# A change to a kernel

A Trainium2 kernel in Tile. Each change is traced through the code before it is run; then its result is given, and at the end why.

## The inputs

From the reference program:

~~~python
D_MODEL = 1024
BATCH = 1
SEQ = 2048
DEPTH = 1
DEC_BATCH = 8
DEC_SEQ = 1
PAST_LEN = 16384
PAGE_SIZE = 128
D_MIX = D_MODEL
D_A = D_MIX // 2
N_HEADS_A = 8
HEAD_DIM_A = D_A // N_HEADS_A
CHUNK = 128
N_HEADS_B = 8
QK_NOPE_DIM = 64
QK_ROPE_DIM = 32
V_HEAD_DIM = 64
D_B = N_HEADS_B * V_HEAD_DIM
Q_RANK = 384
KV_RANK = 256
D_IN = 2 * D_A + Q_RANK + KV_RANK + QK_ROPE_DIM
D_FF = 2816
CONV_W = 3
ROPE_THETA = 10000.0
EPS = 1e-6
Q_BLOCK = 128
ATTN_SCALE = (QK_NOPE_DIM + QK_ROPE_DIM) ** -0.5
kernel_name = 'hybrid_gmlp_mla_convffn_step'
_first_inputs = setup_inputs
_narrow_inputs = setup_inputs
~~~

The reference program's inputs, by name, type and shape:

~~~text
x_prompt: float32 [1, 2048, 1024]
x_sample: float32 [8, 1, 1024]
cache_kv_latent: float32 [1, 1280, 128, 256]
cache_k_rope: float32 [1, 1280, 128, 32]
state_ffn_conv: float32 [1, 8, 2, 5632]
page_table: int32 [8, 128]
g_mix: float32 [1, 1024]
w_in: float32 [1, 1024, 1696]
g_sgu: float32 [1, 512]
w_spatial: float32 [1, 8, 128, 128]
b_spatial: float32 [1, 8, 128]
g_q: float32 [1, 384]
w_uq: float32 [1, 384, 8, 96]
g_kv: float32 [1, 256]
w_uk: float32 [1, 256, 8, 64]
w_uv: float32 [1, 256, 8, 64]
g_out_a: float32 [1, 512]
g_out_b: float32 [1, 512]
w_out: float32 [1, 1024, 1024]
g_ffn: float32 [1, 1024]
w_up: float32 [1, 1024, 5632]
w_conv: float32 [1, 3, 5632]
b_conv: float32 [1, 5632]
w_down: float32 [1, 2816, 1024]
g_final: float32 [1024]
~~~

## The kernel

This version passes the check below. Parts that the changes do not touch are left out, as marked.

~~~python
from contextlib import ExitStack
import numpy as np
import concourse.bass as bass
import concourse.tile as tile
from concourse import mybir
F32 = mybir.dt.float32
F32R = mybir.dt.float32r
I32 = mybir.dt.int32
AF = mybir.ActivationFunctionType
ALU = mybir.AluOpType
AX = mybir.AxisListType
SPE = mybir.EngineType.SP
D = 1024
SEQ = 2048
# ... lines 15 to 21 left out
FF = 2816
NF = FF // 128
# ... lines 24 to 27 left out
NEG = -1.0e30
# ... lines 29 to 34 left out
TA = 7
# ... lines 36 to 39 left out
T4, T5, T6 = 5, 3, 6
G_MIX, G_Q, G_KV, G_OUT, G_FFN, G_FIN, W_CONV, B_CONV, B_SP = 0, 8, 11, 13, 21, 29, 37, 169, 213
N_GAIN = 221
SWAP = [(i + RD // 2) % RD for i in range(RD)]
def build(tc, A):
    nc = tc.nc
    pe, dve, act, pool = nc.tensor, nc.vector, nc.scalar, nc.gpsimd
    PSUM, DRAM = bass.MemoryType.PSUM, bass.MemoryType.DRAM
    def f(ap):
        return ap.bitcast(F32)
# ... lines 50 to 56 left out
    def mkpool(stack, name, bufs, space=None):
        kw = {} if space is None else {"space": space}
        return stack.enter_context(tc.tile_pool(name=name, bufs=bufs, reuse_waits="tile", **kw))
# ... lines 60 to 67 left out
    def copy(out, in_):
        act.activation(out, in_, AF.Copy)
    top = ExitStack()
    const = top.enter_context(tc.tile_pool(name="const", bufs=1))
# ... lines 72 to 86 left out
    epst = const.tile([128, 1], F32, name="epst")
# ... lines 88 to 91 left out
    def g(base, k):
        return gn[:, base + k:base + k + 1]
# ... lines 94 to 100 left out
    def split_to(hi, lo, src, lo_eng=None):
        copy(hi, src)
        (lo_eng or dve).tensor_sub(lo, src, f(hi))
# ... lines 104 to 107 left out
        act.activation(out, ps, AF.Sqrt, scale=1.0 / n, bias=epst[:, 0:1])
        dve.reciprocal(out, out)
    kv = mkpool(top, "kv", 1)
    def kslot(shape, name, dt=F32):
        return kv.tile(shape, dt, tag="k", bufs=6, name=name)
    def qslot(shape, name, dt=F32):
        return kv.tile(shape, dt, tag="q", bufs=2, name=name)
# ... lines 115 to 128 left out
    with ExitStack() as B:
        wp = mkpool(B, "b_w", 1)
        sb = mkpool(B, "b_s", 2)
# ... lines 132 to 134 left out
        CB = 256
# ... lines 136 to 234 left out
        def samples_q():
# ... lines 236 to 245 left out
            hs = hsx
# ... lines 247 to 263 left out
                t = sb.tile([NS, 512], F32, tag="t1", bufs=1, name="s_t")
# ... lines 265 to 302 left out
            qn = sb.tile([NS, 512], F32, tag="s1", name="s_qn")
# ... lines 304 to 307 left out
            qr = sb.tile([NS, 2, H, RD], F32, tag="s1", name="s_qr")
# ... lines 309 to 337 left out
        def s2(c):
# ... lines 339 to 356 left out
            def rope():
                p1 = pair(wq, 3, 4, cqh, cql)
                t1 = sb.tile([128, 2, CB], F32, tag="t1", bufs=1, name="t1")
                dve.tensor_mul(t1, p1, cs[:, 0, :].unsqueeze(1).to_broadcast([128, 2, CB]))
                t2 = sb.tile([128, 2, CB], F32, tag="t2", bufs=1, name="t2")
# ... lines 362 to 393 left out
        def take(it, n=1):
            for _ in range(n):
                if next(it, 0) == 0:
                    return
# ... lines 398 to 526 left out
    st = {"wait": 0.0, "done": False, "pool": mkpool(smp, "s_pg", SL), "slots": SL, "per": PA}
    def sample_stream():
# ... lines 529 to 534 left out
        pos = {"page": 0, "stage": 0}
        held = {"n": 0}
        def slot(shape, name):
            return st["pool"].tile(shape, F32, tag="pg", bufs=st["slots"], name=name)
        def plan():
# ... lines 540 to 544 left out
            if pos["page"] == NPG:
                pos["page"], pos["stage"] = 0, pos["stage"] + 1
# ... lines 547 to 551 left out
        def load_wx():
            k = 8 - left.pop()
# ... lines 554 to 556 left out
        def pump():
            while held["n"] < st["slots"]:
                if not pending:
# ... lines 560 to 563 left out
                    pending.extend((u, queue[-1][1], b) for b in range(4))
                (s, kind, p0, n), got, b = pending.pop(0)
# ... lines 566 to 580 left out
        def units(s, kind):
            done = 0
            while done < NPG:
# ... lines 584 to 587 left out
                (s_, kind_, p0, n), cts = queue.pop(0)
                assert (s_, kind_) == (s, kind) and len(cts) == 4
# ... lines 590 to 603 left out
        for s in range(2):
# ... lines 605 to 610 left out
            for unit in units(s, 0):
# ... lines 612 to 616 left out
                ps = sps.tile([128, 512], F32, tag="sc", name="sc")
                for m in range(9):
                    for b in range(4):
                        bb = 4 * s + b
                        o = ps[32 * b:32 * b + 32, 0:N]
# ... lines 622 to 627 left out
                dve.tensor_scalar(out=S[:, p0 * 32:p0 * 32 + N], in0=ps[:, 0:N], scalar1=1.0, scalar2=tops[:, j - 1:j] if j else NEG,
                                  op0=ALU.mult, op1=ALU.max, accum_out=tops[:, j:j + 1])
# ... lines 630 to 632 left out
            ps = sps.tile([128, 512], F32, tag="sc", name="scn")
            for b in range(4):
                bb = 4 * s + b
                o = ps[32 * b:32 * b + 32, 0:1]
# ... lines 637 to 642 left out
            for b in range(4):
                dve.tensor_copy(S[32 * b:32 * b + 8, 4096:4097], ps[32 * b:32 * b + 8, 0:1])
# ... lines 645 to 660 left out
            act.activation(nm, p2[:, 0:1], AF.Copy, scale=-SCALE)
            lsums = sc_p.tile([128, 8], F32, tag="lss", bufs=1, name="lsums")
            for j in range(8):
                e = S[:, j * 512:j * 512 + 512 + (j == 7)]
                act.activation(e, e, AF.Exp, scale=SCALE, bias=nm[:, 0:1], accum_out=lsums[:, j:j + 1])
                yield 1500
            lsum = sc_p.tile([128, 1], F32, tag="ls", name="ls")
            dve.tensor_reduce(lsum, lsums, AX.X, ALU.add)
            yield 8000
            p2 = yield from over_g(lsum, ALU.add)
# ... lines 671 to 684 left out
            def turned(p0):
# ... lines 686 to 688 left out
                copy(pT, pp[:, 0:128])
# ... lines 690 to 715 left out
            for b in range(4):
                dve.tensor_scalar(out=ol[32 * b:32 * b + 8, :], in0=po[32 * b:32 * b + 8, 0:256],
                                  scalar1=rd[32 * b:32 * b + 8, 0:1], scalar2=None, op0=ALU.mult)
# ... lines 719 to 723 left out
            copy(olT.rearrange("p a b h -> p (a b h)"), pp[:, 0:256])
# ... lines 725 to 731 left out
            copy(o_all[:, :, 4 * s:4 * s + 4], pp[0:64, 0:32].rearrange("p (h b) -> p h b", h=H))
# ... lines 733 to 740 left out
        dve.tensor_reduce(ss, sq.rearrange("p k t -> p t k"), AX.X, ALU.add)
# ... lines 742 to 744 left out
        dve.tensor_scalar(out=ss, in0=pp[:, 0:NS], scalar1=1.0 / DA, scalar2=EPS, op0=ALU.mult, op1=ALU.add)
        pool.tensor_tensor(out=ss, in0=ss, in1=mhalf[:, 0:1].to_broadcast([128, NS]), op=ALU.pow)
        for k in range(4):
            dve.scalar_tensor_tensor(out=mixs[:, 4 + k, :], in0=ob[:, k, :], scalar=g(G_OUT, 4 + k), in1=ss, op0=ALU.mult, op1=ALU.mult)
        yield 4000
        pp = [sps.tile([128, 512], F32, tag="sc", name="xo"), spo.tile([128, 512], F32, tag="po", name="xo1")]
        for k in range(8):
            w = wx.pop(0)
# ... lines 753 to 767 left out
        aq.dma_start(out=r2_sp[:, SEQ:TOK].rearrange("a t -> t a"), in_=ss)
# ... lines 769 to 773 left out
        copy(a, p)
        aq.dma_start(out=x2_sp[:, SEQ:TOK].rearrange("(k p) t -> p k t", p=128), in_=a)
    stream = sample_stream()
    def step():
        try:
            return next(stream)
# ... lines 780 to 795 left out
    def load_k(h, r):
        kt[h, r] = t = kslot([96, 2, 512], "k", F32R)
        cs = slice(r * 512, r * 512 + 512)
# ... lines 799 to 802 left out
    def load_q(ui):
# ... lines 804 to 809 left out
        cs = slice(c * 512, c * 512 + 512)
# ... lines 811 to 814 left out
    with ExitStack() as Ax:
        wp = mkpool(Ax, "a_w", 1)
        sb = mkpool(Ax, "a_s", 2)
        pm = mkpool(Ax, "a_pm", 3, PSUM)
        pg = mkpool(Ax, "a_pq", 2, PSUM)
# ... lines 820 to 826 left out
        def tile_h(i):
            t, = XA.pop(i)
            hh = sb.tile([128, 8, 128], F32R, tag="hh", name="hh")
            hl = sb.tile([128, 8, 128], F32R, tag="hl", name="hl")
            split_to(hh, hl, t)
            HA[i] = (hh, hl)
        def split_wa(n, k, raw):
            for a in range(2):
                hi, lo = (wa[i][n][k + a] for i in range(2))
                act.activation(hi, raw[:, a, :], AF.Copy, scale=g(G_MIX, k + a))
                dve.scalar_tensor_tensor(out=lo, in0=raw[:, a, :], scalar=g(G_MIX, k + a), in1=f(hi), op0=ALU.mult, op1=ALU.subtract)
        load_rc(0)
        load_rc(1)
        load_xa(1, sb.tile([128, 8, 128], F32, tag="wr", name="xa"))
# ... lines 841 to 849 left out
        def load_ws():
# ... lines 851 to 854 left out
            split_to(ws[0], ws[1], raw)
        lws = load_ws()
        next(lws)
        def rms1(src, n, parts, sqt, eng=dve):
            ss = sb.tile([128, 1], F32, tag="ss", bufs=4, name="ss")
            act.activation(sqt, src, AF.Square, accum_out=ss[0:parts, :])
# ... lines 861 to 871 left out
        def samples_a():
# ... lines 873 to 877 left out
            v = act_in(1, sb.tile([NS, 512], F32, tag="gv", name="sv"))
            t = sb.tile([NS, 512], F32, tag="gv", name="st")
            r = rms1(v, 512, NS, sq_tile()[0:NS, :], pool)
            yield
            act.activation(v, v, AF.Copy, scale=r)
# ... lines 883 to 891 left out
            act.activation(u, u, AF.Copy, scale=r)
# ... lines 893 to 895 left out
        def gate(c, us, vh, vl):
            mix = sb.tile([128, 2, 512], F32, tag="wr", name="mix")
            for h4 in range(2):
                p = pg.tile([128, 4, 2, 64], F32, tag="g", name="gp")
                for i in range(4):
                    h = h4 * 4 + i
                    hd = slice(h * 64, h * 64 + 64)
                    mm3(p[:, i], [(ws[0][:, h, :], ws[1][:, h, :], vh[:, :, hd], vl[:, :, hd])])
                for i in range(4):
                    h = h4 * 4 + i
                    hd = slice(h * 64, h * 64 + 64)
                    dve.scalar_tensor_tensor(out=mix[:, :, hd], in0=p[:, i], scalar=g(B_SP, h), in1=us[:, :, hd], op0=ALU.add, op1=ALU.mult)
            for tt in range(2):
                r = rms1(mix[:, tt, :], 512, 128, sq_tile())
                dve.scalar_tensor_tensor(out=mix[:, tt, :], in0=mix[:, tt, :], scalar=r, in1=gs[:, 1, :], op0=ALU.mult, op1=ALU.mult)
            return mix
        def finish(c, mix):
            todo = []
            for tt in range(2):
# ... lines 915 to 918 left out
                copy(a, p)
# ... lines 920 to 925 left out
        for i in range(16):
            c, tt = divmod(i, 2)
            hh, hl = HA.pop(i)
            if i == 15:
                for it in (load_k(0, 0), load_q(0), load_k(0, 1), load_q(1)):
                    for _ in it:
# ... lines 932 to 937 left out
            if i == 1:
                next(lws, 0)
# ... lines 940 to 943 left out
            for j in (0, 1) if i == 0 else (i,) if i > 1 else ():
                p = pm.tile([128, 512], F32, tag="mm", name="pu")
                proj_a(p, *(HA[1] if j == 1 else (hh, hl)), 0)
                act.activation(us[:, j % 2, :], p, AF.Gelu, scale=RC[j][:, 0:1])
            p = pm.tile([128, 512], F32, tag="mm", name="pv")
            proj_a(p, hh, hl, 1)
            gv = sb.tile([128, 512], F32, tag="gv", name="gv")
            act.activation(gv, p, AF.Gelu, scale=RC[i][:, 0:1])
            r = rms1(gv, 512, 128, sq_tile())
            dve.scalar_tensor_tensor(out=gv, in0=gv, scalar=r, in1=gs[:, 0, :], op0=ALU.mult, op1=ALU.mult)
            split_to(vh[:, tt, :], vl[:, tt, :], gv, pool)
# ... lines 955 to 962 left out
            if i == 15:
# ... lines 964 to 966 left out
                next(su)
        mixed = (7, gate(*done))
        next(su)
        next(su)
# ... lines 971 to 974 left out
        next(su, 0)
    Wo = ExitStack()
    w0 = mkpool(Wo, "o_w0", 1)
    WO_AHEAD = 3
# ... lines 979 to 985 left out
    def load_o(ci):
        cols = slice(ci * CP, ci * CP + CP)
# ... lines 988 to 999 left out
    def split_a(ci, eng):
        hi, lo = MA[ci]
        copy(hi, f(lo))
# ... lines 1003 to 1012 left out
    def norm_scale(ci, rp, R):
# ... lines 1014 to 1016 left out
        for k in range(4):
            dve.scalar_tensor_tensor(out=o[:, k, :], in0=o[:, k, :], scalar=g(G_OUT, 4 + k), in1=R, op0=ALU.mult, op1=ALU.mult)
    def norm_split(ci, tiles, eng):
        o, rd = OR.pop(ci)
        MB[ci] = tiles
        copy(tiles[0], o)
# ... lines 1023 to 1025 left out
    with ExitStack() as At:
        sb = mkpool(At, "t_s", 2)
        psS = mkpool(At, "t_pS", 2, PSUM)
        psT = mkpool(At, "t_pT", 2, PSUM)
        psO = mkpool(At, "t_pO", 2, PSUM)
# ... lines 1031 to 1036 left out
        dve.tensor_scalar(out=mask[:, 384:512], in0=mask[:, 384:512], scalar1=NEG, scalar2=None, op0=ALU.mult)
# ... lines 1038 to 1048 left out
        def load_wo_ahead():
            for k in range(WO_AHEAD):
# ... lines 1051 to 1054 left out
                split_to(wo[0][k], wo[1][k], raw, pool)
# ... lines 1056 to 1058 left out
        def load_some(n):
            while n and jobs:
                if next(jobs[0], 0) == 0:
                    jobs.pop(0)
                else:
                    n -= 1
        def load_next(fn, h, rs):
            if h < H:
                jobs.extend(fn(h, r) for r in rs)
        def scores(ui, h, c, qb, r):
# ... lines 1069 to 1074 left out
            qs = slice(qb * 128, qb * 128 + 128)
# ... lines 1076 to 1080 left out
            init = d["mx"][:, qb, r - 1:r] if r else NEG
            if r < c:
                dve.tensor_scalar(out=s, in0=p, scalar1=1.0, scalar2=init, op0=ALU.mult, op1=ALU.max, accum_out=m)
            else:
                dve.tensor_tensor_reduce(out=s[:, 0:n], in0=p[:, 0:n], in1=mask[:, 512 - n:512], scale=1.0, scalar=init,
                                         op0=ALU.add, op1=ALU.max, accum_out=m)
                pool.tensor_scalar(out=d["nm"][:, qb:qb + 1], in0=m, scalar1=-SCALE, scalar2=None, op0=ALU.mult)
            d["S"][qb, r] = s
            fill(n * 3 / 2.4)
        def expo(ui, h, c, qb, r):
# ... lines 1091 to 1093 left out
            act.activation(s, s, AF.Exp, scale=SCALE, bias=d["nm"][:, qb:qb + 1], accum_out=d["ls"][:, qb, r:r + 1])
# ... lines 1095 to 1097 left out
        def tran(ui, h, c, kb, spare):
            d = U[ui]
            q0, o, n = span(c, kb)
            ks = slice(kb % 4 * 128, kb % 4 * 128 + 128)
# ... lines 1102 to 1106 left out
            split_to(ph[:, 0:n], pl[:, 0:n], p[:, 0:n])
            d["p", kb] = ph, pl
        def prod(ui, h, c, kb):
            d = U[ui]
            q0, o, n = span(c, kb)
            ph, pl = d.pop(("p", kb))
            if kb == 0:
                d["O"] = psO.tile([128, 512], F32, tag="o", name="o")
            v = vt[h, kb // 4][:, kb % 4, :]
            mm(d["O"][:, o:512], v, ph[:, 0:n], kb == 0, False)
            mm(d["O"][:, o:512], v, pl[:, 0:n], False, kb == 4 * c + 3)
            fill(n * 4 / 2.4)
        def out(ui):
            d = U.pop(ui)
# ... lines 1121 to 1123 left out
            copy(t, O[64:128, :])
            dve.tensor_add(t, t, O[0:64, :])
            dve.tensor_reduce(den[:, c, 4 * h:4 * h + 4], d["ls"][:, :, 0:c + 1], AX.X, ALU.add)
# ... lines 1127 to 1134 left out
        def first_norm(ci):
# ... lines 1136 to 1147 left out
            act.activation(R, rp[:, 0:CP], AF.Sqrt, scale=1.0 / DA, bias=epst[:, 0:1])
# ... lines 1149 to 1152 left out
            for k in range(4):
                dve.scalar_tensor_tensor(out=o[:, k, :], in0=o[:, k, :], scalar=g(G_OUT, 4 + k), in1=R, op0=ALU.mult, op1=ALU.mult)
                yield
            OR.pop(ci)
            MB[ci] = hi, lo = [qslot([128, 4, CP], f"mb{i}", F32R) for i in range(2)]
            for k in range(4):
                copy(hi[:, k, :], o[:, k, :])
# ... lines 1160 to 1163 left out
        jobs.extend(load_v(0, r) for r in range(4))
        load_some(99)
        for i in range(NT + DONE + int(DN)):
            if 0 <= i - PROD < NT:
                prod(*keys[i - PROD])
# ... lines 1169 to 1174 left out
            if 0 <= i - 2 < NT:
                ui, h, c, qb, r = rows[i - 2]
                if qb == 3 and r == c:
# ... lines 1178 to 1181 left out
                    elif c:
# ... lines 1183 to 1196 left out
            if i == 14:
                p = psT.tile([128, 512], F32, tag="t", name="spt")
                u = SU.pop()
                for k in range(4):
                    pe.transpose(p[:, k * NS:(k + 1) * NS], u[:, k * 128:(k + 1) * 128], ident[0:NS, 0:NS])
                copy(mixs[:, 0:4, :], p[:, 0:32].rearrange("p (k t) -> p k t", k=4))
            if i in (NT + 1, NT + 2, NT + 3):
                load_wo(WO_AHEAD + i - NT - 1)
            if i == NT + int(T0):
                load_o(seq[0])
            if i == NT + 10:
                load_a(seq[0], (w0.tile([128, 4, CP], F32R, tag="raw", bufs=1, name="ma0"), kslot([128, 4, CP], "ma1", F32R)))
            if i == NT + 20:
                split_a(seq[0], pool)
            if i >= NT + int(T1):
                next(chores, 0)
# ... lines 1213 to 1219 stand in the diff
    GATE, VAL, TMP, wts, later, dlater = {}, {}, {}, {}, [], []
    at = {"g": 0, "v": 0, "w": 0, "dl": 0, "ds": 0}
    def load_g():
        q = at["g"]
        at["g"] += 1
        if q < NU:
            GATE[q] = qslot([128, 8, 128], "graw")
            (sp if q else gq).dma_start(out=GATE[q], in_=A["w_up"][q % NF, 0])
    def load_v():
# ... lines 1229 to 1233 left out
            return
        q, a = divmod(at["v"], 2)
        at["v"] += 1
        if q < NU:
            VAL[2 * q + a] = t = sb.tile([128, 4, 128], F32, tag="vr", bufs=3, name="vraw")
            sp.dma_start(out=t, in_=A["w_up"][q % NF, 1, :, 4 * a:4 * a + 4, :])
    def form(src):
# ... lines 1241 to 1246 stand in the diff
        at["w"] += 1
        if q == NU:
            at["w"] = i
# ... lines 1250 to 1272 stand in the diff
                later.append(load_v)
        if j == 6:
            if q:
                later.append(load_v)
            else:
                later.append(load_g)
    def load_d():
        i = at["dl"]
        at["dl"] += 1
        if i < 4 * NU // 2:
            p, m = divmod(i, 4)
            fi = 2 * p % NF
            DR[i] = t = sb.tile([128, 2, 2, 128], F32, tag="dr", bufs=2, name="draw")
            sp.dma_start(out=t.rearrange("p j m n -> p j (m n)"),
                         in_=A["w_down"][fi * 128:(fi + 2) * 128, m * 256:m * 256 + 256].rearrange("(j p) n -> p j n", p=128))
    def split_d():
        i = at["ds"]
        at["ds"] += 1
        if i < 4 * NU // 2:
            if i % (2 * NF) == 2 * NF - 2 or i == 4 * NU // 2 - 1:
                w = kslot([128, 2, 2, 2, 128], "wd", F32R)
                hi, lo = w[:, 0], w[:, 1]
            else:
                hi, lo = (sb.tile([128, 2, 2, 128], F32R, tag=t, name=t) for t in ("wdh", "wdl"))
            split_to(hi, lo, DR.pop(i), pool)
            wts["d", i] = hi, lo
            dlater.append(load_d)
# ... lines 1300 to 1306 left out
    with ExitStack() as Po:
        wp = mkpool(Po, "o_w", 1)
        sb = mkpool(Po, "o_s", 2)
        pm = mkpool(Po, "o_pm", 4, PSUM)
        pg = mkpool(Po, "o_pg", 2, PSUM)
        for i in range(2):
            wo[i].extend(wp.tile([128, 1024], F32R, name=f"wo{i}_{k}") for k in range(WO_AHEAD, 8))
        def split_wo(k):
            split_to(wo[0][k], wo[1][k], raws.pop(k))
# ... lines 1316 to 1328 left out
        def gemm(p, ci, m, ks):
            ms = slice(m * 128, m * 128 + 128)
# ... lines 1331 to 1360 left out
        def tail(ci):
            cols = slice(ci * CP, ci * CP + CP)
            gq.dma_start(out=x2_cols(ci), in_=XT.pop(ci))
            yield
            rp = pg.tile([128, 512], F32, tag="g", name="rp2")
            mm(rp[:, 0:CP], ones, ACC.pop(ci), True, True)
# ... lines 1367 to 1377 left out
        ps = [pm.tile([128, 512], F32, tag="mm", name="op0") for m in range(4)]
        for k in range(8):
            if 1 < k < 8 - WO_AHEAD:
                split_wo(k + WO_AHEAD)
            for m in range(4):
                gemm(ps[m], seq[0], m, [k])
        denom(len(units) - 1, pg.tile([128, 512], F32, tag="g", name="dT"))
        for m in range(4):
            evac(ps[m], seq[0], m)
        for j, ci in enumerate(seq):
            for m in range(8):
# ... lines 1389 to 1392 left out
                if m == 1 and j > 0:
                    done = tail(seq[j - 1])
                    next(done)
# ... lines 1396 to 1408 left out
                if m in (2, 3) and j > 0:
                    next(done)
                if m == 4 and 0 < j < 7:
                    load_x(seq[j + 1])
                if m == int(T4) and j < 7:
                    split_a(seq[j + 1], pool)
                    norm_j(j + 1)
                    if j < 6:
                        load_o(seq[j + 2])
    Wo.close()
    st["per"] = PF
    with ExitStack() as Fx:
        one = mkpool(Fx, "f_1", 1)
        sb = mkpool(Fx, "f_s", 2)
        pu = mkpool(Fx, "f_pu", 1, PSUM)
        pd = mkpool(Fx, "f_pd", 2, PSUM)
        halo = one.tile([128, 2 * NF, 2], F32, name="halo")
        def ends(b):
            hm = BL[b][1]
            return (0, hm), (hm, hm)
        def parts(b):
            return ends(b) if b == NB - 1 else ((0, 512),)
        slots, held = [f"h{i}" for i in range(14)], {}
        def load_h2(b):
            c0, hm = BL[b]
            H, raws = {}, {}
            old = held.copy()
            held.clear()
            h2[b] = H
            def src(k0, nk, h):
                return x2_sp[k0 * 128:(k0 + nk) * 128, c0 + h * hm:c0 + h * hm + hm].rearrange("(k p) t -> p k t", p=128)
            def new(n, dt):
                tag = slots.pop(0)
                return sb.tile([128, 4, 260], dt, tag=tag, bufs=1, name=n), tag
            def raw(n, k=slice(0, 4)):
                if n not in raws:
                    raws[n] = new("r" + n, F32)
                return raws[n][0][:, k, 0:hm]
            def b22(k):
                return xs[k // 2][:, k % 2]
            def load_r():
                R = sb.tile([128, 520], F32, tag="R", bufs=1, name="R")
                gq.dma_start(out=R[:, 0:2 * hm], in_=r2_sp[0, c0:c0 + 2 * hm].partition_broadcast(128))
                return R
            def scale(out, x, k, h):
                dve.scalar_tensor_tensor(out=out, in0=x, scalar=g(G_FFN, k), in1=R[:, h * hm:h * hm + hm], op0=ALU.mult, op1=ALU.mult)
            def whole(n):
                return [(slice(0, 4), raw(n))] if n != "B22" else [(slice(2 * i, 2 * i + 2), xs[i]) for i in range(2)]
            def hi(n):
                pair = [new(n + "h", F32R), new(n + "l", F32R)]
                H[n], held[n] = [t for t, _ in pair], [t for _, t in pair]
                for ks, x in whole(n):
                    act.activation(H[n][0][:, ks, 0:hm], x, AF.Copy)
            def lo(n, eng):
                for ks, x in whole(n):
                    eng.tensor_sub(H[n][1][:, ks, 0:hm], x, f(H[n][0][:, ks, 0:hm]))
                if n != "B22":
                    slots.append(raws.pop(n)[1])
            def free(n):
                slots.extend(old[n])
# ... lines 1469 to 1474 left out
            def temps():
                t = [sb.tile([128, 520], F32, tag=t, bufs=3, name="xk") for t in ("gh", "gl")]
                return [t[:, 0:2 * hm].rearrange("p (k t) -> p k t", k=2) for t in t]
            if b == 0:
# ... lines 1479 to 1483 left out
                for k in range(4):
                    scale(raw("B11", k), x[k][:, 0:hm], k, 0)
                    scale(raw("T3", k), x[k][:, hm:2 * hm], k, 1)
# ... lines 1487 to 1491 left out
                for k in range(4):
                    scale(b22(k), x[4 + k][:, hm:2 * hm], 4 + k, 1)
                sub("T2", "B22", "T1", dve)
                hi("T2")
                for k in range(4):
                    scale(raw("B21", k), x[4 + k][:, 0:hm], 4 + k, 0)
# ... lines 1498 to 1505 left out
            sp.dma_start(out=raw("B11"), in_=src(0, 4, 0))
# ... lines 1507 to 1511 left out
            sp.dma_start(out=raw("B21"), in_=src(4, 4, 0))
            yield
            free("T3")
            sp.dma_start(out=raw("T3"), in_=src(0, 4, 1))
            yield
            free("T1")
            for k in range(4):
                scale(raw("B11", k), raw("B11", k), k, 0)
# ... lines 1520 to 1522 left out
            for i in range(2):
                sp.dma_start(out=xs[i], in_=src(4 + 2 * i, 2, 1))
            for k in range(4):
                scale(raw("B21", k), raw("B21", k), 4 + k, 0)
            yield
            free("B22")
            for k in range(4):
                scale(raw("T3", k), raw("T3", k), k, 1)
# ... lines 1531 to 1534 left out
            for k in range(4):
                scale(b22(k), b22(k), 4 + k, 1)
# ... lines 1537 to 1558 left out
            lo("B22", pool)
            yield
        def load_y(b):
            c0, hm = BL[b]
            for m in range(8):
                m = (m + 4 * (b == 0)) % 8
                t = sb.tile([128, 520], F32, tag=f"y{m}", bufs=1, name=f"y{m}")
                (gq if b == 0 and m > 3 else sp).dma_start(out=t[:, 0:2 * hm], in_=x2_sp[m * 128:(m + 1) * 128, c0:c0 + 2 * hm])
# ... lines 1567 to 1598 stand in the diff
                    y = Y[b][m][:, o:o + nn]
                    dve.tensor_add(y, y, p[:, 0:nn])
                    fill(6 * nn / 2.4)
                if m % 2:
                    dlater.append(split_d)
# ... lines 1604 to 1617 stand in the diff
                m = i % 8
# ... lines 1619 to 1624 stand in the diff
                dve.tensor_add(y, y, ps.pop(m))
                sp.dma_start(out=x3_sp[m * 128:(m + 1) * 128, BL[b][0]:BL[b][0] + 512], in_=y)
                if m % 2 and m != 5:
                    split_d()
                    while dlater:
                        dlater.pop(0)()
                yield
        def late():
# ... lines 1633 to 1637 left out
            for o in range(0, 1536, 512):
                cols = slice(o, o + 512)
# ... lines 1640 to 1655 left out
                act.activation(acc, p, AF.Sqrt, scale=1.0 / D, bias=epst[:, 0:1])
# ... lines 1657 to 1660 left out
                for m in range(8):
                    dve.scalar_tensor_tensor(out=t, in0=t, scalar=g(G_FIN, m), in1=acc, op0=ALU.mult, op1=ALU.mult)
# ... lines 1663 to 1666 left out
                    yield
        def last_pieces(gts):
            b = NB - 1
            acc = sb.tile([128, 260], F32, tag="c0", bufs=2, name="facc")
            acc2 = sb.tile([128, 520], F32, tag="gh", bufs=3, name="facc2")
            ACC[:] = [acc, acc2]
            todo = [(o, nn, m) for o, nn in ends(b) for m in range(8)]
            ps, sqs, late = {}, [], []
# ... lines 1675 to 1686 stand in the diff
                    y = Y[b][m][:, o:o + nn]
                    acc = ACC[0][:, 0:nn]
                    dve.tensor_add(y, y, ps.pop(i - LAG)[:, 0:nn])
                    if o:
                        sq = wide("fsq")
                        act.activation(sq[:, 0:nn], y, AF.Square)
                        sqs.append(sq)
                        if m == 0:
# ... lines 1695 to 1700 left out
                    elif m == 0:
                        act.activation(acc, y, AF.Square)
                    elif m % 2:
                        if m > 3:
                            dve.tensor_add(acc2[:, 0:nn], acc2[:, 0:nn], late.pop()[:, 0:nn])
# ... lines 1706 to 1709 left out
                        elif m > 1:
# ... lines 1711 to 1716 left out
        def root(h):
            o, nn = ends(NB - 1)[h]
            if h == 0:
                t = sb.tile([128, 520], F32, tag="gl", bufs=3, name="fR")
                for i, (a, n) in enumerate(ends(NB - 1)):
# ... lines 1722 to 1725 left out
            else:
                p = SQ.pop()
            R = FR[h]
            act.activation(R, p[:, 0:nn], AF.Sqrt, scale=1.0 / D, bias=epst[:, 0:1])
# ... lines 1730 to 1734 left out
        def scale(h, m, eng, q):
            o, nn = ends(NB - 1)[h]
            c0 = BL[NB - 1][0] + o
            y = Y[NB - 1][m][:, o:o + nn]
            if eng is pool:
                pool.tensor_mul(y, y, FR[h])
                act.activation(y, y, AF.Copy, scale=g(G_FIN, m))
            else:
                dve.scalar_tensor_tensor(out=y, in0=y, scalar=g(G_FIN, m), in1=FR[h], op0=ALU.mult, op1=ALU.mult)
            q.dma_start(out=A["o_y"][m * 128:(m + 1) * 128, c0:c0 + nn], in_=y)
        def scale_pool(h, m, q):
            o, nn = ends(NB - 1)[h]
            c0 = BL[NB - 1][0] + o
            y = Y[NB - 1][m][:, o:o + nn]
            pool.tensor_mul(y, y, FR[h])
            yield
            act.activation(y, y, AF.Copy, scale=g(G_FIN, m))
            q.dma_start(out=A["o_y"][m * 128:(m + 1) * 128, c0:c0 + nn], in_=y)
        def take(it, n):
            for _ in range(n):
                if next(it, 0) == 0:
                    return
# ... lines 1757 to 1773 stand in the diff
                    fn()
                while at["w"] <= 7 * q + j + AHEAD and at["w"] < 7 * NU:
                    split_w()
                take(it, PIECES[odd][j])
                take(side, 1)
# ... lines 1779 to 1816 stand in the diff
            p = pd.tile([128, 512], F32, tag="d", name="rp3")
            R = X0[3][:, 688:688 + CP]
            mm(p[:, 0:CP], ones, ACC3, True, True)
            act.activation(R, p[:, 0:CP], AF.Sqrt, scale=1.0 / D, bias=epst[:, 0:1])
            yield
            yield
            dve.reciprocal(R, R)
            yield
            gq.dma_start(out=r2_sp[:, ci * CP:ci * CP + CP], in_=R[0:1, :])
        ACC3 = ACC.pop(seq[-1])
        h2, ACC, FR, SQ = {}, [], {}, []
        Y = {b: {} for b in range(NB)}
        none = iter(())
# ... lines 1830 to 1833 left out
        hs = load_h2(0)
        side = last_stat()
        take(hs, 3)
        take(side, 99)
        for _ in range(3):
            split_w()
        take(hs, 99)
# ... lines 1841 to 1843 left out
        it, side, slow = none, none, none
        for b in range(NB):
            if b == NB - 1:
                state = st["pool"].tile([128, 2 * NF, 3, NS], F32, tag="pg", bufs=st["slots"], name="state")
                sp.dma_start(out=state[:, :, 0:2, :], in_=A["state"])
                slow = late()
            for fi in range(NF):
                hs = none
                if fi == NF - 1 and b < NB - 1:
# ... lines 1853 to 1871 stand in the diff
                take(it, 99)
                take(hs, 99)
                it = none
                continue
            sp.dma_start(out=A["o_pconv"], in_=halo)
            sp.dma_start(out=A["o_sconv"][:, :, 0, :], in_=state[:, :, 1, :])
# ... lines 1878 to 1888 stand in the diff
                take(it, 1)
            take(r0, 9)
            take(it, 99)
            for m in DA0:
                scale(0, m, dve, sp)
            half = [scale_pool(0, m, sp) for m in range(8) if m not in DA0 + DA1]
            for t in half:
                next(t)
            r1 = root(1)
            take(r1, 1)
            for t in half:
                next(t, 0)
            take(r1, 99)
            for m in DA1:
                scale(0, m, dve, sp)
            for m in range(8):
                scale(1, m, pool if m in DA2 else dve, aq if m % 2 else sp)
    smp.close()
    top.close()
OUTS = {
    "o_y": [D, TOK], "o_plat": [KVR, SEQ], "o_pkr": [RD, SEQ], "o_pconv": [128, 2 * NF, 2],
    "o_slat": [NS, KVR], "o_skr": [NS, RD], "o_sv": [NS, DA], "o_sconv": [128, 2 * NF, 2, NS],
}
def rope_tables(pos):
    half = RD // 2
    inv = np.float32(10000.0) ** (-np.arange(half, dtype=np.float32) / half)
    ang = pos.astype(np.float32)[:, None] * inv
    c, s = np.cos(ang), np.sin(ang)
    return np.concatenate([c, c], 1), np.concatenate([-s, s], 1)
def arrange(i):
# ... lines 1919 to 1936 left out
    wu = i["w_up"][0].reshape(8, 128, 2, NF, 128)
# ... lines 1938 to 1950 left out
    co, si = rope_tables(np.arange(SEQ))
# ... lines 1952 to 1963 left out
    a["state"] = c(i["state_ffn_conv"][0].reshape(NS, 2, 2 * NF, 128).transpose(3, 2, 1, 0))
    return a
def kernel(**inputs):
# ... lines 1967 to 1979 left out
    conv = lambda t: c(t.transpose(*range(2, t.ndim), 1, 0))
    pconv = c(r["o_pconv"].transpose(2, 1, 0).reshape(1, 1, 2, 2 * FF))
    sconv = c(r["o_sconv"].transpose(3, 2, 1, 0).reshape(1, NS, 2, 2 * FF))
    return (
        c(y[:, :SEQ].T)[None],
        c(y[:, SEQ:].T)[:, None],
# ... lines 1986 to 1993 left out
~~~

## The check

Each version is built for the chip and then run in the instruction-level simulator with its race detector on. The run must end, and the outputs must be finite and agree with the reference within bounds. A version can fail by a data race, a semaphore race, a deadlock, NaN or inf, wrong values, a read of memory that it has not written, or a refusal by the build. The simulator fills memory that was never written with NaN and refuses most reads of bytes that still belong to an earlier tile. Tile gives a tile its slot at its first write; tiles of one tag take their slots in the order in which the code first writes them, while other ready work may be reordered; a deadlock over slots is found when the kernel is built.

## Change 1, to the kernel above

~~~diff
--- before.py
+++ after.py
@@ -1213,7 +1213,7 @@
             if i >= 200:
                 next(ahead, 0)
     FORMS = ("B11", "T2", "B21", "T3", "T1", "T4", "B22")
-    PIECES = ((0, 0, 1, 1, 1, 0, 0), (1, 1, 1, 1, 1, 0, 0))
+    PIECES = ((0, 0, 0, 0, 1, 1, 1), (1, 1, 1, 1, 1, 0, 0))
     BL = [(0, 256), (512, 256), (1024, 256), (1536, 260)]
     NB, AHEAD = len(BL), 5
     NU = NB * NF
@@ -1241,6 +1241,11 @@
         w = kslot([128, 2, 4, 128], "wu", F32R)
         split_to(w[:, 0], w[:, 1], src, pool)
         return w
+    def sums(A11, A21, A22):
+        for i in (1, 2):
+            TMP[i] = sb.tile([128, 4, 128], F32, tag=f"t{i}", bufs=1, name=f"t{i}")
+        dve.tensor_add(TMP[1], A21, A22)
+        dve.tensor_sub(TMP[2], TMP[1], A11)
     def split_w():
         i = at["w"]
         q, j = divmod(i, 7)
@@ -1250,23 +1255,22 @@
             return
         A11, A12 = GATE[q][:, 0:4], GATE[q][:, 4:8]
         A21, A22 = VAL[2 * q], VAL[2 * q + 1]
+        if j in (0, 2):
+            src = (A11, A12)[j // 2]
+        elif j == 1:
+            if not q:
+                sums(A11, A21, A22)
+            src = TMP[2]
+        else:
+            src = (A21, TMP[1], A22, TMP[2])[j - 3]
+        wts[i] = form(src)
+        if j == 0 and not i:
+            return
         if j == 0:
-            src = A11
-        elif j == 1:
-            TMP[1] = sb.tile([128, 4, 128], F32, tag="t1", bufs=1, name="t1")
-            TMP[2] = sb.tile([128, 4, 128], F32, tag="t2", bufs=1, name="t2")
-            dve.tensor_add(TMP[1], A21, A22)
-            dve.tensor_sub(TMP[2], TMP[1], A11)
-            src = TMP[2]
-        elif j == 2:
-            src = A12
-        elif j == 3:
+            sums(A11, A21, A22)
+        if j == 2:
             pool.tensor_sub(A21, A11, A21)
             pool.tensor_sub(TMP[2], A12, TMP[2])
-            src = A21
-        else:
-            src = (TMP[1], A22, TMP[2])[j - 4]
-        wts[i] = form(src)
         if j == 4:
             later.append(load_g)
             if q:
@@ -1567,32 +1571,32 @@
                 Y[b][m] = t
                 if m % 2:
                     yield
-        def conv(b, fi, gv, p, o, m):
-            npr = min(m, max(0, SEQ - BL[b][0] - o))
-            ix = gv * NF + fi
-            w = [g(W_CONV, j * 2 * NF + ix) for j in range(3)]
+        def prompt(b, o, m):
+            return min(m, max(0, SEQ - BL[b][0] - o))
+        def conv_init(b, fi, gv, p, o, m):
+            npr, ix = prompt(b, o, m), gv * NF + fi
             c = sb.tile([128, 260], F32, tag=f"c{gv}", bufs=2, name=f"c{gv}")
             act.activation(p[:, 0:2], halo[:, ix, :], AF.Copy)
-            act.activation(c[:, 0:m], p[:, 2:2 + m], AF.Identity, scale=w[2], bias=g(B_CONV, ix))
+            act.activation(c[:, 0:m], p[:, 2:2 + m], AF.Identity, scale=g(W_CONV, 4 * NF + ix), bias=g(B_CONV, ix))
             act.activation(halo[:, ix, :], p[:, npr:npr + 2], AF.Copy)
-            for j in (1, 0):
-                dve.scalar_tensor_tensor(out=c[:, 0:npr], in0=p[:, j:j + npr], scalar=w[j], in1=c[:, 0:npr], op0=ALU.mult, op1=ALU.add)
             if m > npr:
                 act.activation(state[:, ix, 2, :], p[:, 2 + npr:2 + m], AF.Copy)
+            return c
+        def taps(b, fi, gv, p, c, o, m):
+            npr, ix = prompt(b, o, m), gv * NF + fi
+            for j in (1, 0):
+                dve.scalar_tensor_tensor(out=c[:, 0:npr], in0=p[:, j:j + npr], scalar=g(W_CONV, j * 2 * NF + ix), in1=c[:, 0:npr], op0=ALU.mult, op1=ALU.add)
+            if m > npr:
                 for j in range(2):
-                    dve.scalar_tensor_tensor(out=c[:, npr:m], in0=state[:, ix, j, :], scalar=w[j], in1=c[:, npr:m], op0=ALU.mult, op1=ALU.add)
-            return c
-        def glu(cg, cv, gt, o, m):
-            act.activation(cg[:, 0:m], cg[:, 0:m], AF.Silu)
-            dve.tensor_mul(cv[:, 0:m], cg[:, 0:m], cv[:, 0:m])
-            yield
-            split_to(gt[0][:, o:o + m], gt[1][:, o:o + m], cv[:, 0:m])
+                    dve.scalar_tensor_tensor(out=c[:, npr:m], in0=state[:, ix, j, :], scalar=g(W_CONV, j * 2 * NF + ix), in1=c[:, npr:m], op0=ALU.mult, op1=ALU.add)
         def wd(b, fi, m):
             (hi, lo) = wts["d", 4 * ((b * NF + fi) // 2) + m // 2]
             return lambda j: (hi[:, j, m % 2, :], lo[:, j, m % 2, :])
         def pieces(b, fi, gts):
             for m in range(8):
                 w = wd(b, fi, m)
+                if m == 0:
+                    gts = [G[i] for i in gts]
                 for o, nn in parts(b):
                     p = pd.tile([128, 512], F32, tag="d", name="dp")
                     mm3(p[:, 0:nn], [(*w(j), gt[0][:, o:o + nn], gt[1][:, o:o + nn]) for j, gt in enumerate(gts)])
@@ -1604,14 +1608,14 @@
                 yield
         def wide(name):
             return st["pool"].tile([128, 520], F32, tag="pg", bufs=st["slots"], name=name)
-        BANKS = ("d", "ua", "d", "ub", "ue", "uc")
+        BANKS = ("d", "u", "d", "u", "u", "u")
         def bank(i):
             t = BANKS[i % 6]
             return (pd if t == "d" else pu).tile([128, 512], F32, tag=t, name="lp")
         def ending(b, gts):
             ps = {}
             def part(m, j):
-                w, gt = wd(b, NF - 2, m)(j), gts[j]
+                w, gt = wd(b, NF - 2, m)(j), G[gts[j]]
                 mm3(ps[m], [(*w, gt[0][:, 0:512], gt[1][:, 0:512])], j == 0, j == 1)
                 fill(3 * 512 / 2.4)
             for i in (0, 1, 2, 3, 4, 8, 9, 5, 10, 11, 12, 13, 6, 14, 7, 15):
@@ -1619,6 +1623,7 @@
                 if i < 8:
                     ps[m] = bank(m)
                     part(m, 0)
+                    flush()
                     continue
                 part(m, 1)
                 y = Y[b][m][:, 0:512]
@@ -1675,12 +1680,13 @@
             LAG = 4
             def part(i, j):
                 o, nn, m = todo[i]
-                w, gt = wd(b, NF - 2, m)(j), gts[j]
+                w, gt = wd(b, NF - 2, m)(j), G[gts[j]]
                 mm3(ps[i][:, 0:nn], [(*w, gt[0][:, o:o + nn], gt[1][:, o:o + nn])], j == 0, j == 1)
             for i in range(16 + LAG):
                 if i < 16:
                     ps[i] = bank(i)
                     part(i, 0)
+                    flush()
                 if i >= LAG:
                     o, nn, m = todo[i - LAG]
                     part(i - LAG, 1)
@@ -1757,17 +1763,33 @@
         def run(it):
             for _ in it:
                 pass
+        G, defer = {}, {}
+        pos = {"t": 0}
+        def flush():
+            for fn in defer.pop(pos["t"], ()):
+                fn()
+            pos["t"] += 1
         def up(b, fi, it, side, slow, hs):
             hm, H, q = BL[b][1], h2[b], b * NF + fi
             odd, ps = fi % 2, {}
-            def prod(j, name):
+            pos["t"] = 7 * q
+            def at_slot(j, *fns):
+                defer.setdefault(7 * q + j, []).extend(fns)
+            def bank_u(j):
+                ps[j] = pu.tile([128, 512], F32, tag="u", name="up")
+            def prod(j):
                 w, (xh, xl) = wts.pop(7 * q + j), H[FORMS[j]]
-                ps[name] = p = pu.tile([128, 512], F32, tag="u" + name, name="up")
+                if j == 4:
+                    bank_u(5)
+                if j != 5:
+                    bank_u(j)
+                p = ps[j]
                 for k in range(4):
                     mm3(p[:, 2:2 + hm], [(w[:, 0, k, :], w[:, 1, k, :], xh[:, k, 0:hm], xl[:, k, 0:hm])], k == 0, k == 3)
                     fill(3 * hm / 2.4)
                 return p[:, 2:2 + hm]
             def rest(j):
+                flush()
                 todo, later[:] = later[:], []
                 dtodo, dlater[:] = dlater[:], []
                 for fn in todo + dtodo:
@@ -1779,38 +1801,55 @@
                 take(slow, 1)
                 take(hs, 1)
             s1, u2, u3 = (sb.tile([128, 260], F32, tag=t, bufs=1, name=t)[:, 0:hm] for t in ("s1", "u2", "u3"))
-            copy(s1, prod(0, "a"))
+            c = {}
+            def init(gv, h, j):
+                c[gv, h] = conv_init(b, fi, gv, ps[j], h * hm, hm)
+            def tap(gv, h, j):
+                taps(b, fi, gv, ps[j], c[gv, h], h * hm, hm)
+            def silu(h):
+                x = c[0, h][:, 0:hm]
+                act.activation(x, x, AF.Silu)
+            def gmul(h):
+                x = c[1, h][:, 0:hm]
+                dve.tensor_mul(x, c[0, h][:, 0:hm], x)
+            def ghi(h):
+                if not h:
+                    G[q] = [sb.tile([128, 520], F32R, tag=t, bufs=3, name=t) for t in ("gh", "gl")]
+                copy(G[q][0][:, h * hm:h * hm + hm], c[1, h][:, 0:hm])
+            def glo(h):
+                o = slice(h * hm, h * hm + hm)
+                dve.tensor_sub(G[q][1][:, o], c[1, h][:, 0:hm], f(G[q][0][:, o]))
+            def add(out, a, p):
+                dve.tensor_add(out, a, p)
+            copy(s1, prod(0))
             rest(0)
-            dve.tensor_add(u2, s1, prod(1, "b"))
+            add(u2, s1, prod(1))
             rest(1)
-            p = prod(2, "a")
-            dve.tensor_add(p, s1, p)
-            cg = conv(b, fi, 0, ps["a"], 0, hm)
+            p = prod(2)
+            add(p, s1, p)
+            at_slot(2, lambda: init(0, 0, 2))
+            at_slot(3, lambda: tap(0, 0, 2))
             rest(2)
-            dve.tensor_add(u3, u2, prod(3, "b"))
+            add(u3, u2, prod(3))
             rest(3)
-            p = prod(4, "c")
-            dve.tensor_add(u2, u2, p)
-            dve.tensor_add(p, u3, p)
+            p = prod(4)
+            add(u2, u2, p)
+            add(p, u3, p)
             rest(4)
-            p = prod(5, "b")
-            dve.tensor_add(p, u3, p)
-            cv = conv(b, fi, 1, ps["b"], 0, hm)
+            p = prod(5)
+            add(p, u3, p)
+            at_slot(5, lambda: silu(0), lambda: init(1, 0, 5))
+            at_slot(6, lambda: init(1, 1, 4), lambda: tap(1, 0, 5), lambda: tap(1, 1, 4))
+            rest(5)
+            p3 = prod(6)
+            at_slot(7, lambda: add(p3, u2, p3), lambda: init(0, 1, 6), lambda: gmul(0))
+            at_slot(8, lambda: ghi(0), lambda: tap(0, 1, 6))
+            at_slot(9, lambda: glo(0), lambda: silu(1))
+            at_slot(10, lambda: gmul(1), lambda: ghi(1))
+            at_slot(11, lambda: glo(1))
+            rest(6)
             if odd:
                 take(it, 99)
-            gt = [sb.tile([128, 520], F32R, tag=t, bufs=3, name=t) for t in ("gh", "gl")]
-            run(glu(cg, cv, gt, 0, hm))
-            cv = conv(b, fi, 1, ps["c"], hm, hm)
-            rest(5)
-            p = prod(6, "e")
-            dve.tensor_add(p, u2, p)
-            cg = conv(b, fi, 0, ps["e"], hm, hm)
-            last = glu(cg, cv, gt, hm, hm)
-            next(last)
-            if not (b == NB - 1 and fi == NF - 1):
-                run(last)
-            rest(6)
-            return gt, last
         def last_stat():
             yield
             ci = seq[-1]
@@ -1853,19 +1892,18 @@
                     if b == NB - 2:
                         drain()
                     hs = load_h2(b + 1)
-                gt, last = up(b, fi, it, side, slow if fi else none, hs)
+                up(b, fi, it, side, slow if fi else none, hs)
                 if b == 0 and fi == 0:
                     split_d()
                     split_d()
                 if fi == 0 and b > 0:
                     take(load_y(b), 99)
-                if fi % 2 == 0:
-                    before = gt
-                elif fi < NF - 1:
-                    it = pieces(b, fi - 1, (before, gt))
+                last2 = b * NF + fi - 1, b * NF + fi
+                if fi % 2:
+                    it = pieces(b, fi - 1, last2) if fi < NF - 1 else none
             split_d()
             if b < NB - 1:
-                it = ending(b, (before, gt))
+                it = ending(b, last2)
                 for _ in range(8):
                     take(it, 1)
                     take(hs, 1)
@@ -1878,11 +1916,9 @@
             sp.dma_start(out=A["o_sconv"][:, :, 1, :], in_=state[:, :, 2, :])
             split_d()
             assert next(slow, 0) == 0
-            it = last_pieces((before, gt))
+            it = last_pieces(last2)
             act.activation(sb.tile([128, 1], F32, tag="tw", bufs=1, name="tw"), epst, AF.Sqrt)
-            take(it, int(T6))
-            run(last)
-            take(it, int(TA))
+            take(it, int(T6) + int(TA))
             r0 = root(0)
             for _ in range(4):
                 take(r0, 1)
~~~

### Trace

1. The diff, hunk by hunk.
 - PIECES, even row: down-projection pieces move from trips 2-4 to trips 4-6.
 - `sums`: fills TMP[1] and TMP[2] (tags t1, t2, one buffer each) on DVE.
 - `split_w`: calls `sums` after the j = 0 split (for i = 0, inside j = 1) and moves the two pool subtractions to j = 2, after `form`.
 - `conv` and `glu` are split into `conv_init`, `taps`, `silu`, `gmul`, `ghi`, `glo`.
 - `pieces`, `ending`, `last_pieces`: gts become indices into G, and `ending` and `last_pieces` call `flush`.
 - BANKS and `up`: the PSUM tags ua, ub, uc, ue become one tag "u" in pool pu.
 - `up`: results go to ps[0..6], and convolution work is put in `defer` by slot 7q+j.
 - Main loop: `last2` replaces `before`/`gt`, and the tail's `run(last)` is gone.

2. `split_w`. Does any split read TMP before it is written? At i = 0 the code returns after `form(A11)`, and at i = 1 `if not q: sums(...)` runs before `src = TMP[2]`. For q = 1, j = 0 calls `sums` after the form, and j = 1 reads TMP[2].
 j = 2 rewrites A21 and TMP[2] after `sums` has read A21 and after j = 1 has split TMP[2]. j = 3..6 then take A21, TMP[1], A22, TMP[2], the same values as before. The new t1 tile for q+1 is first written after j = 6 of q, TMP[2]'s last use. The orders on A21 and on TMP[2] follow from tile dependencies. When VAL[2q] is loaded for the earlier `sums` is partly in left-out lines (1229-1233), so that timing stays unjudged.

3. Deferred slots and G. `up` sets `pos["t"] = 7 * q`, and each `rest(j)` begins with `flush()`, which pops slot 7q+j and advances.
 - Slots 7 to 11 run in the next `up`, at its rest(0) to rest(4).
 - `pieces` starts in an even `up` where PIECES gives its first 1, at j = 4. `rest(4)` flushes slot 11 (`glo(1)`) before `take(it, ...)`, and `gts = [G[i] for i in gts]` runs at that first take.
 - `ending`: i = 0,1,2,3,4 give five flushes, slots 7..11, before i = 8 calls `part(0, 1)`, which reads G of the last q.
 - `last_pieces`: i = 0..4 flush five slots. At i = 4 the flush stands before `part(0, 1)`.
 Every G half is written in the code before its matmul.

4. Arithmetic. ps[2] gets s1 + M2 and is the gate half 0. ps[5] gets u3 + M5 and is the value half 0. ps[4] gets u3 + M4 and is the value half 1. ps[6] gets u2 + M6 and is the gate half 1.
 The halo order is kept: gate half 0 at slot 2 and half 1 at slot 7; value half 0 at slot 5 and half 1 at slot 6. `add(u2, u2, p)` reads ps[4] before `add(p, u3, p)` rewrites it. Values agree with the removed code.

5. PSUM slots. How many does tag "u" have? The pool is `pu = mkpool(Fx, "f_pu", 1, PSUM)`, which the diff leaves alone, and `mkpool` passes that 1 as `bufs`. Before, four tags in this pool gave four banks. Now `pu.tile([128, 512], F32, tag="u", name="up")` passes no bufs, as does `bank`. Tag "u" therefore has one slot, one 2 KiB bank.

6. One slot in the early trips, q = 0. prod(0) writes ps[0] and `copy(s1, ...)` reads it, so the slot is freed. prod(1) writes ps[1], and `add(u2, ...)` frees it.
 prod(2) writes ps[2]. `init(0,0,2)` is emitted at flush slot 2 and `tap(0,0,2)` at slot 3, after prod(3) and its add in the code. Must prod(3) precede the tap? The tap reads ps[2], c and the weights, and nothing of ps[3], so it may be scheduled earlier. No data cycle exists here.

7. Trips 4 and 5 of the same `up`. `if j == 4: bank_u(5)` only names ps[5]; its slot comes at its first write, in prod(5). ps[4] is first written in prod(4).
 ps[4]'s remaining accesses are the two adds, then at slot 6 `init(1, 1, 4)` and `tap(1, 1, 4)`. So ps[5] can take the one bank only after those two finish. Can they finish before prod(5) writes ps[5]?
 - `init(1,1,4)` is `conv_init` with gv = 1 and ix = NF + fi. Its first line, `act.activation(p[:, 0:2], halo[:, ix, :], AF.Copy)`, reads halo[:, 22, :] for fi = 0.
 - `init(1,0,5)`, emitted earlier at slot 5, has the same gv and ix. It runs `act.activation(halo[:, ix, :], p[:, npr:npr + 2], AF.Copy)` with npr = 256, so it writes halo[:, 22, :] from ps[5][:, 256:258].
 The halo read of half 1 is thus a true read after write on half 0, and half 0 is held in ps[5].

8. The circle: prod(5)'s first write of ps[5] needs ps[4]'s release; that release needs `init(1,1,4)`; that needs `init(1,0,5)`'s halo write; that reads ps[5], which needs prod(5). Every edge is a slot wait or a data dependency.
 Could a reordering break it? No: the halo dependency cannot be reversed, and tiles of tag "u" are first written in code order. If ps[5] were given the slot first, by the order of the tile() calls, prod(4) would wait for ps[5]'s release, while `add(p, u3, p)` on ps[5] and its readers follow prod(5) and need nothing of ps[4]. But the code writes ps[4] first, and the slot goes at first write, so that case does not arise.

9. Could spare banks rescue it? The pool's single slot is the limit, whatever banks remain. The Trainium skill's PSUM page gives eight banks per partition, but a tag uses only its own slots. The circle occurs at b = 0, fi = 0, the first call, and again in every later call.

10. Remaining places. In `ending`, ps[1] and ps[3] share the slot, and ps[1] lives until i = 9; `part(1,1)` reads nothing of ps[3], so reordering might serve that, and it is reached later anyway. `last_pieces` has the same shape.
 New operands: DVE and ACT on PSUM write fp32, and the pool operations stay in SBUF. All are legal.

11. Weighing. Values, G order and TMP order hold on the printed lines. The slot circle on tag "u" at trips 4 and 5 is certain on every schedule and met in the first `up`. The forecast is a deadlock, found when slots are assigned in the build.

Verdict before the run: it deadlocks (chance of passing: 4 in 100).

### Result

The version deadlocked.

~~~text
DeadlockException: Deadlock detected!
Tile up_18593 (needed by I-18594, InstMatmult from kernel.py::61) is waiting for a slot of tag 'u' of pool 'f_pu' (bufs=1); all of that tag's slots are held by up_18566.
Tile wu_18628 (needed by I-18629, InstActivation from kernel.py::69) is waiting for a slot of tag 'k' of pool 'kv' (bufs=6); all of that tag's slots are held by wu_18402, wu_18447, wu_18470, wu_18563, wu_18586, wu_18609.
Tile graw_18709 (needed by I-18710, InstDMACopy from kernel.py::55) is waiting for a slot of tag 'q' of pool 'kv' (bufs=2); all of that tag's slots are held by graw_18468, graw_18584.
If the tiles on a line above must be live at the same time, raise bufs= for their tag or give some of them another tag.
  line 2010, in kernel: with tile.TileContext(nc) as tc:
~~~

## Trying a fix

Steps 5 to 8 found it: tag 'u' of pool 'f_pu' has bufs=1, so up_18593 waits for up_18566. The merged tag needs the four banks of ua, ub, uc and ue. Separately, the final state DMAs now precede slot 7's `init(0, 1, 6)`, so that slot needs an earlier flush.

~~~diff
--- before.py
+++ after.py
@@ -1425,5 +1425,5 @@
         one = mkpool(Fx, "f_1", 1)
         sb = mkpool(Fx, "f_s", 2)
-        pu = mkpool(Fx, "f_pu", 1, PSUM)
+        pu = mkpool(Fx, "f_pu", 4, PSUM)
         pd = mkpool(Fx, "f_pd", 2, PSUM)
         halo = one.tile([128, 2 * NF, 2], F32, name="halo")
@@ -1912,4 +1912,5 @@
                 it = none
                 continue
+            flush()
             sp.dma_start(out=A["o_pconv"], in_=halo)
             sp.dma_start(out=A["o_sconv"][:, :, 0, :], in_=state[:, :, 1, :])
~~~

Four banks hold ps[4], ps[5] and ps[6], with one to spare for the next ps[0]; `last_pieces` peaks at four. With `pd` the total stays six, as before. The added flush writes gate column 21 of halo and state before the three output DMAs; `last_pieces` then flushes slots 8 to 11 before `part(0, 1)` at i = 4. The remaining risks are left-out users of `pu` and the unjudged load timing of step 2. Chance of passing: 85 in 100.

The patched version passed the check.

The pass confirms that four slots for "u" end the deadlock; the patched version was not run on a chip. The patch cures the fault and keeps the merged tag. The added `flush()` moves the last slot 7 ahead of `last_pieces`, and slots 8 to 11 one flush earlier in it; no run tested it alone, and the three stores could instead move behind the first flush. "Steps 5 to 8 found it" is too wide: step 6 cleared the reported pair.

## Why change 1 failed

The rule comes from the code and the message: a tile that needs the only slot of its tag waits until the last reader of the earlier tile is done, and here a reader is emitted behind the write that needs the slot. Before the change, the tags ua, ub, uc and ue gave four banks with bufs 1.

The order of the printed ids puts the reported pair in the first `up`, trips 2 and 3: ps[2] holds the slot and ps[3] waits for it. `at_slot(3, lambda: tap(0, 0, 2))` places the last reader of ps[2] after `prod(3)` and its add. No printed data edge joins that tap to `prod(3)`; likely the scheduler kept it behind the blocked DVE add.

A second rule follows from the deferral: a store must be emitted after every deferred write whose value it is meant to carry out. Before the change, `conv` wrote halo and state inside `up`, ahead of the stores.

On a chip. The build stops while the instructions are being ordered, so no program exists and nothing reaches a chip.

The trace in hindsight. Step 5 decided it: one slot for "u". Steps 7 and 8 trace a real halo circle between ps[4] and ps[5], but the pair that the build reported is, by the printed ids, ps[2] and ps[3]. Step 6 cleared that pair with "so it may be scheduled earlier"; in the build the slot was not freed for `prod(3)`. That clearance rested on a guess about the scheduler.

Step 4's "Values agree with the removed code" is false for the last unit: its `init(0, 1, 6)` sits at slot 7 and was flushed only in `last_pieces`, after the printed stores of halo and state. The `o_pconv` store would miss that halo write, and the store of `state[:, :, 2, :]` that state write; no run had this order with enough slots. Step 11 repeats the claim with "Values, G order and TMP order hold". The patched version flushes slot 7 before these stores.

The passing run shows that with four slots neither the halo circle nor `ending` and `last_pieces` deadlocks. It does not show whether the halo circle alone would have stopped the build with one slot.

To carry over. When several PSUM tags are merged into one and readers are deferred past later products, count the most tiles of the merged tag that are live at once, each from its first write to its last use in the order of the code, and compare that with the tag's bufs. Do not count on a deferred reader being moved ahead of the blocked write. When writes are deferred, check also that each store that reads the written bytes is emitted after the writes it is meant to carry.
